# A change to a kernel

A Trainium2 kernel in raw Bass for eight cores. Each change is traced through the code before it is run; then its result is given, and at the end why.

## The inputs

From the reference program:

~~~python
D_MODEL = 2048
BATCH = 2
SEQ = 4096
DEPTH = 2
DEC_BATCH = 16
DEC_SEQ = 32
PAST_LEN = 1024
CHUNK = 64
N_MIXERS = 2
N_CONV_LAYERS = (DEPTH + N_MIXERS - 1) // N_MIXERS
N_ATTN_LAYERS = DEPTH // N_MIXERS
CONV_K = 31
N_HEADS = 32
N_KV_HEADS = 4
HEAD_DIM = 64
GROUP = N_HEADS // N_KV_HEADS
WINDOW = 128
N_BUCKETS = 32
MAX_DISTANCE = 128
D_FF = 5632
FFN_K = 3
EPS = 1e-6
NEG_INF = -1e30
ATTN_SCALE = HEAD_DIM ** -0.5
def setup_inputs(seed: int = 0) -> dict:
    key = jax.random.key(seed)
    ks = iter(jax.random.split(key, 40))
    D = D_MODEL
    win_cache = min(WINDOW, PAST_LEN)
    def nrm(shape, scale):
        return jax.random.normal(next(ks), shape, jnp.float32) * scale
    return {
        "x_prompt": nrm((BATCH, SEQ, D), 1.0),
        "x_sample": nrm((DEC_BATCH, DEC_SEQ, D), 1.0),
        "c_prompt": nrm((BATCH, D), 1.0),
        "c_sample": nrm((DEC_BATCH, D), 1.0),
        "cache_conv": nrm((N_CONV_LAYERS, DEC_BATCH, CONV_K - 1, D), 0.5),
        "cache_k": nrm((N_ATTN_LAYERS, DEC_BATCH, win_cache, N_KV_HEADS, HEAD_DIM), 1.0),
        "cache_v": nrm((N_ATTN_LAYERS, DEC_BATCH, win_cache, N_KV_HEADS, HEAD_DIM), 1.0),
        "cache_ffn": nrm((DEPTH, DEC_BATCH, FFN_K - 1, D_FF), 1.0),
        "w_mod": nrm((DEPTH, D, 6 * D), 0.5 * D ** -0.5),
        "b_mod": nrm((DEPTH, 6 * D), 0.02),
        "g_norm": 1.0 + nrm((DEPTH, 4, D), 0.05),
        "conv_w_in": nrm((N_CONV_LAYERS, D, 2 * D), D ** -0.5),
        "conv_b_in": nrm((N_CONV_LAYERS, 2 * D), 0.02),
        "conv_w_dw": nrm((N_CONV_LAYERS, CONV_K, D), CONV_K ** -0.5),
        "conv_b_dw": nrm((N_CONV_LAYERS, D), 0.02),
        "conv_ln_g": 1.0 + nrm((N_CONV_LAYERS, D), 0.05),
        "conv_ln_b": nrm((N_CONV_LAYERS, D), 0.02),
        "conv_w_out": nrm((N_CONV_LAYERS, D, D), D ** -0.5),
        "conv_b_out": nrm((N_CONV_LAYERS, D), 0.02),
        "attn_w_q": nrm((N_ATTN_LAYERS, D, N_HEADS * HEAD_DIM), D ** -0.5),
        "attn_w_k": nrm((N_ATTN_LAYERS, D, N_KV_HEADS * HEAD_DIM), D ** -0.5),
        "attn_w_v": nrm((N_ATTN_LAYERS, D, N_KV_HEADS * HEAD_DIM), D ** -0.5),
        "attn_w_o": nrm((N_ATTN_LAYERS, N_HEADS * HEAD_DIM, D), (N_HEADS * HEAD_DIM) ** -0.5),
        "attn_sinks": nrm((N_ATTN_LAYERS, N_HEADS), 0.5),
        "rel_bias": nrm((N_BUCKETS, N_HEADS), 0.3),
        "ffn_w_up": nrm((DEPTH, D, 2 * D_FF), D ** -0.5),
        "ffn_w_dw": nrm((DEPTH, FFN_K, D_FF), FFN_K ** -0.5),
        "ffn_b_dw": nrm((DEPTH, D_FF), 0.02),
        "ffn_w_down": nrm((DEPTH, D_FF, D), D_FF ** -0.5),
    }
~~~

## The kernel

This version passes the check below. Parts that the changes do not touch are left out, as marked.

~~~python
from contextlib import ExitStack
import numpy as np
import concourse.bass as bass
import concourse.mybir as mybir
from concourse.bass_utils import run_bass_kernel_spmd
F32 = mybir.dt.float32
BF16 = mybir.dt.bfloat16
AF = mybir.ActivationFunctionType
ALU = mybir.AluOpType
D = 2048
NCH = 16
DFF = 5632
NJ = 44
T = 1312
# ... lines 15 to 25 left out
MODG = {"start": [(0, b, b + 1) for p in range(8) for b in (8 + p, p)], "conv": [(0, 16, 40)], "ffn0": [(0, 40, 48), (1, 0, 40)], "ffn1": [(1, 40, 48)]}
# ... lines 27 to 31 left out
XW = 1400
# ... lines 33 to 39 left out
    def up(self, step, by=1):
        self.n += by
        self.at[step] = self.n
        return self.sem, by
# ... lines 44 to 47 left out
def _pv_layout():
    off = {}
    n = 0
    for name, cols in [("gnorm", 8 * 16), ("bmod", 2 * 96), ("cbin", 32), ("cwdw", 512), ("eye", 32), ("cbdw", 16),
                       ("lng", 16), ("lnb", 16), ("cbout", 16), ("fwdw", 2 * 3 * NJ), ("fbdw", 2 * NJ),
                       ("cT", 48), ("hm", 1), ("sink", 16)]:
# ... lines 54 to 56 left out
PVO, NV = _pv_layout()
# ... lines 58 to 113 left out
class Prog:
# ... lines 115 to 120 left out
    def dram(self):
        nc = self.nc
        I = lambda n, s: nc.dram_tensor(n, s, F32, kind="ExternalInput").ap()
# ... lines 124 to 126 left out
        self.cconv = I("cconv", [128, NCH, 2, 30])
        self.ck = I("ck", [128, 2, 2, 128])
        self.cv = I("cv", [128, 2, 256])
# ... lines 130 to 150 left out
    def alloc(self, ctx):
# ... lines 152 to 157 left out
        self.PV = sb("PV", [128, NV], F32)
# ... lines 159 to 162 left out
        self.SQ = [sb(f"SQ{i}", [128, 480], BF16) for i in range(NSQ)]
# ... lines 164 to 186 left out
        if ph == "in":
            return x, [], row[0:4], None, row[4]
        return x, row[0:4], row[4:6] + row[0:2], row[6], row[7]
    def z(self, t):
        a, b = RT[0][t]
        o, n = RO[0][t] + 16 * (b - a), b - a
        return self.Rb[:, 2 * o:2 * o + NCH * n].rearrange("p (c t) -> p c t", c=NCH)
    def conv_mem(self):
        R, Rb = self.R, self.Rb
        o = RO[0][0]
        self.XC, self.WD, self.UB, self.SIG = [], [], [], []
        for i in range(2):
            self.XC.append(Rb[:, 2 * o:2 * o + 4 * XW].rearrange("p (i t) -> p i t", i=4)); o += 2 * XW
        for i in range(2):
            self.WD.append(Rb[:, 2 * o:2 * o + 1024].rearrange("p (g m) -> p g m", m=32)); o += 512
        assert o <= RO[0][0] + 16 * 448
        o = RO[0][1]
        for i in range(2):
# ... lines 205 to 210 stand in the diff
        o = RO[0][2]
        w = T - 30
        self.S1, self.S2, self.MU = [R[:, o + k * w:o + (k + 1) * w] for k in range(3)]; o += 3 * w
        self.A = [R[:, o + k * 450:o + (k + 1) * 450] for k in range(3)]; o += 3 * 450
        self.ONESF = R[:, o:o + 128]; o += 128
        assert o <= RO[0][2] + 16 * 448
    def attn_mem(self):
        R, Rb = self.R, self.Rb
        o = 0
        def f32(n):
            nonlocal o
            v = R[:, o:o + n]
            o += n
            return v
        def b16(n):
            nonlocal o
            v = Rb[:, 2 * o:2 * o + n]
            o += (n + 1) // 2
# ... lines 229 to 253 left out
        self.S = [f32(4 * 194).rearrange("p (j c k) -> p j c k", j=2, c=2) for _ in range(4)]
# ... lines 255 to 278 left out
    def signals(self, ctx):
        for n in ("mm",
# ... lines 281 to 288 left out
                  "rstd",
                  "tn",
                  "res",
                  "modv",
                  "dg",
                  "u",
                  "ln",
                  "gc",
                  "hid",
                  "bt",
                  "kv",
                  "sb",
                  "mx",
                  "den",
                  "pt",
                  "pn",
                  "oo",
                  "d_be", "d_bw", "d_bt", "d_bs",
                  "pl",
                  "wu0", "wu1", "wu2", "wu3", "wu4",
# ... lines 309 to 314 stand in the diff
    def note(self, key):
        return self.notes[key] if self.known is None and key in self.notes else (self.known or {}).get(key, 0)
    def weight_plan(self):
        L = []
        def mods(stage, step=0, steps=1):
            for layer, b in _share(_mod_blocks(stage), step, steps):
                L.append((("mod", layer, b), self.w_mod[layer, b]))
        for p in range(8):
            mods("start", p, 8)
            if p == 0:
                L.append((("in", 0), self.w_in[0]))
# ... lines 326 to 332 stand in the diff
            if layer == 1:
                L.append((("k", 0), self.w_k[0]))
                L.append((("v", 0), self.w_v[0]))
                for b in range(8):
                    L.append((("q", b), self.w_q[b]))
                for b in range(8):
                    L.append((("o", b), self.w_o[b]))
            for j in range(NJ):
                L.append((("up", layer, j), self.w_up[layer, j]))
                if j >= HEAD:
                    mods(("ffn0", "ffn1")[layer], j - HEAD, NJ - HEAD)
            for i in range(NCH):
                for hh in range(2):
                    L.append((("down", layer, i, hh), self.w_down[layer, i, hh]))
        self.plan, self.plan_ix = [], {}
        seen, spans, was = {"u": 0, "d": 0}, [], None
        for k, (name, src) in enumerate(L):
            kind, size, n = ("d", 2816, 7) if name[0] == "down" else ("u", 4096, 5)
# ... lines 351 to 369 left out
    def pvc(self, name, col):
        o = PVO[name] + col
        return self.PV[:, o:o + 1]
    def pe(self, h):
        S, PS = self.sigs, self.PS
        mm, ev = S["mm"], S["ev"]
        occ = {}
        rot = {"ix": list(range(8)), "i": 0}
        sums = {}
# ... lines 379 to 401 left out
        def add_squares(ph, kind, t, c, w):
            if c == 0:
                take(("st", ph, kind, t), (S["root"], (kind, ph, t)), STB[t])
            h.wait_ge(*S["sq"]((ph, kind, t, c)))
            q = self.note(("sq", ph, kind, t, c))
            acc(("st", ph, kind, t, c), PS[STB[t]][:, 0:w], [(self.ONES[:, :], self.SQ[q][:, 0:w])], c == 0, c == NCH - 1)
        def x_squares(ph, t, n):
            a, b = W0[t] if ph == "in" else STEP[ph][2][t]
            for c in range(sums.get((ph, t), 0), n):
                add_squares(ph, "x", t, c, b - a)
            sums[ph, t] = max(n, sums.get((ph, t), 0))
        def mods(stage, step=0, steps=1):
            for layer, b in _share(_mod_blocks(stage), step, steps):
                k, wt = weights(("mod", layer, b))
                at = _mod_blocks(stage).index((layer, b))
                bi = MODB
                if stage == "start":
                    p = at // 2
                    bi = (4, 7)[p % 2]
                    if at % 2 == 0:
                        take(("mod", stage, p), (S["modv"], ("start", p)), bi)
                elif at == 0:
                    take(("mod", stage), (S["modv"], ("evac", stage)), MODB)
                for jj in range(2):
                    o = 3 * (2 * at + jj)
                    acc(("mod", layer, 2 * b + jj), PS[bi][:, o:o + 3],
                        [(wt[:, c, jj * 128:(jj + 1) * 128], self.SCB[:, c, :]) for c in range(NCH)])
                self.notes["last", k] = ("mod", layer, 2 * b + 1)
# ... lines 430 to 436 stand in the diff
                    for i in range(4):
                        x = h.matmul(PS[bi][32 * i:32 * i + 32, 0:b - a], lhsT=WD[:, i * 8 + g, :],
                                     rhs=X[:, i, a + 4 * g:b + 4 * g], start=(g == 0), stop=(g == 7))
                x.then_inc(*mm.up(("cv", c, n)))
        def proj(ph, src, ready, first=0, end=48, mine=None):
            for n in range(first, end):
                run, t, g = n // 24, n // 8 % 3, n % 8
                a, b = STEP[ph][2][t]
                i = 8 * run + g
                k, wt = weights((ph, i // 2))
                if run == 0 and g == 0 and ph == "o":
                    h.wait_ge(*ready(t))
                ii = i % 2
                if ph == "out" and n < 5:
                    if n == 0:
                        first_outputs()
                else:
                    bi = take((ph, i, t), (S["sq"], (ph, "p", t, i)), mine)
# ... lines 455 to 510 left out
        def up(layer, j, t):
            a, b = FT[layer][t]
            ph = ("out", "o")[layer]
            k, wt = weights(("up", layer, j))
            np2 = b - a + 2
            bg = take(("g", layer, j, t), (ev, ("g", layer, j, t)))
            acc(("g", layer, j, t), PS[bg][:, 0:np2], [(wt[:, c, 0:128], self.hh(layer, t)[:, c, :]) for c in range(NCH)])
            if j < HEAD and t == 1:
                x_squares(ph, 2, {2: 12, 3: 16}[j])
            bv = take(("v", layer, j, t), (S["hid"], (layer, j, t)))
            acc(("v", layer, j, t), PS[bv][:, 0:b - a],
                [(wt[:, c, 128:256], self.hh(layer, t, a, b)[:, c, :]) for c in range(NCH)])
            if t == 2:
                self.notes["last", k] = ("v", layer, j, t)
        def ffn(layer):
# ... lines 526 to 531 left out
            for j in range(HEAD, NJ):
                for t in range(3):
                    up(layer, j, t)
                mods(("ffn0", "ffn1")[layer], j - HEAD, NJ - HEAD)
# ... lines 536 to 624 left out
        def scores(u):
# ... lines 626 to 629 left out
            if jobs == (17,):
                h.wait_ge(*S["pl"]("ks"))
# ... lines 632 to 664 left out
        def weighted(u):
# ... lines 666 to 668 left out
            if u == 0:
                h.wait_ge(*S["pl"]("vz"))
# ... lines 671 to 707 left out
        h.wait_ge(*S["pl"]("ones"))
# ... lines 709 to 726 left out
            self.notes["last", k] = key
        for t in range(3):
            x_squares("in", t, NCH)
        h.wait_ge(*S["zz"]("scb"))
        use([0, 1, 2, 3, 5, 6])
        for p in range(8):
            mods("start", p, 8)
            if p > 0:
                first_rows(p - 1)
        first_rows(7)
        use([0, 1, 2, 3, 5, 6, 7])
        mods("conv", 0, NCH)
        for c in range(1, NCH):
            k, wt = weights(("in", c))
            for t, (a, b) in enumerate(W0):
                bg = take(("g", c, t), (S["sg"], (c, t)))
                acc(("g", c, t), PS[bg][:, 0:b - a], [(wt[:, kk, 128:256], self.h0(t)[:, kk, :]) for kk in range(NCH)])
# ... lines 744 to 751 stand in the diff
            lo, hi = a - 30, b - 30
            bi = take(("lsum", t), (S["ln"], ("mu", t)))
            h.wait_ge(*S["pl"](("acc", NCH - 2, t)))
            h.wait_ge(*ev(("cv", NCH - 1, t)))
            sq = self.SQ[self.note(("sq", "ln", NCH - 1, t))][:, 0:b - a]
            acc(("lsum", t), PS[bi][:, 0:b - a], [(self.ONESF, self.S1[:, lo:hi]), (self.ONES[:, :], self.z(t)[:, NCH - 1, :])])
            bi = take(("lsq", t), (S["ln"], ("var", t)))
            acc(("lsq", t), PS[bi][:, 0:b - a], [(self.ONESF, self.S2[:, lo:hi]), (self.ONES[:, :], sq)])
        use(range(5))
        proj("out", lambda t, c: self.z(t)[:, c, :], lambda t: S["zz"]((t, NCH - 1)))
        ffn(0)
        attn_proj()
        attention()
        ffn(1)
    def queries(self, b, ii, t, n):
        return self.Q[t][:, (2 * b + ii) % 8, n - (0, 5, 11)[t], :]
    def heads_out(self, b, lo, hi):
# ... lines 769 to 772 left out
    def act(self, h):
        S, PS = self.sigs, self.PS
        mm, ev, sq = S["mm"], S["ev"], S["sq"]
# ... lines 776 to 779 left out
        def next_sq(key, taken):
# ... lines 781 to 786 left out
            return self.SQ[q]
        def x_squares(ph, t, n):
            x = self.tile(ph, t)[0]
            w = x.shape[2]
            for c in range(done.get(("x", ph, t), 0), n):
                buf = next_sq((ph, "x", t, c), ("mm", ("st", ph, "x", t, c)))
# ... lines 793 to 798 left out
        def root(ph, kind, t):
            out = self.tile(ph, t)[3 if kind == "p" else 4]
            h.wait_ge(*mm(("st", ph, kind, t, NCH - 1)))
            h.activation(out=out, in_=PS[STB[t]][:, 0:out.shape[1]], func=AF.Sqrt, scale=1.0 / D, bias=EPS
                         ).then_inc(*S["root"].up((kind, ph, t)))
        def norm(ph, t, n):
# ... lines 805 to 811 left out
            TN = self.tile(ph, t)[2]
# ... lines 813 to 828 left out
        def output(ph, i, t, bias):
# ... lines 830 to 839 left out
            buf = next_sq((ph, "p", t, i), ("mm", ("st", ph, "p", t, i)))
# ... lines 841 to 866 left out
        def gate_out(layer, j, t):
            g, gs, _, npc = self.gate(layer, t)
            h.wait_ge(*mm(("g", layer, j, t)))
            if j:
                h.wait_ge(*S["gc"]((layer, j - 1, t)))
                if t == 2:
                    h.wait_ge(*S["pl"](("fst", layer, j - 1)))
# ... lines 874 to 878 left out
        def gelu(layer, j, t):
            cv = self.gate(layer, t)[2]
            h.wait_ge(*S["gc"]((layer, j, t)))
            h.activation(out=cv, in_=cv, func=AF.Gelu_apprx_tanh).then_inc(*S["gel"].up((layer, j, t)))
        def ffn(layer):
# ... lines 884 to 905 left out
                        gelu(layer, *last)
                    last = (j, t)
            gelu(layer, *last)
            ph = ("down0", "down1")[layer]
            h.wait_ge(*S["pl"](("fst", layer, NJ - 1)))
            for i in range(13):
                for t in range(3):
                    output(ph, i, t, 0.0)
            for t in range(3):
                for g in range(3):
                    output(ph, 13 + g, t, 0.0)
                    if g == 2:
                        root(ph, "p", t)
                    if layer == 0 and t == 1:
                        x_squares(ph, 0, SQ_0[3][g])
                        if g == 2:
                            root(ph, "x", 0)
                            norm(ph, 0, 4)
# ... lines 924 to 929 stand in the diff
                z = self.z(t)[:, c, :]
                src = bank(("cv", c, t))
                npc = min(b, TP) - a
                h.wait_ge(*mm(("cv", c, t)))
                if (c, t) == (12, 0):
                    h.wait_ge(*S["d_bw"]("bd"))
                h.activation(out=z[:, 0:npc], in_=src[:, 0:npc], func=AF.Identity, bias=bias)
                buf = next_sq(("ln", c, t), ("pl", ("acc", c, t)) if c < NCH - 1 else ("mm", ("lsq", t)))
                if t == 2:
                    new = src[:, npc:npc + 124].rearrange("p (s t) -> p s t", s=2)[:, :, 30:62]
                    h.activation(out=z[:, npc:npc + 64].rearrange("p (s t) -> p s t", s=2), in_=new, func=AF.Identity, bias=bias)
                    h.activation(out=buf[:, npc:npc + 64].rearrange("p (s t) -> p s t", s=2), in_=new, func=AF.Square, bias=bias)
                h.activation(out=buf[:, 0:npc], in_=src[:, 0:npc], func=AF.Square, bias=bias).then_inc(*ev.up(("cv", c, t)))
        def query(i, t):
            a, b = max(FT[0][t][0], 160), FT[0][t][1]
            src = bank(("q", i, t))[:, 0:b - a].rearrange("p (n q) -> p n q", q=64)
            out = self.Q[t][:, i % 8]
            h.wait_ge(*mm(("q", i, t)))
            h.wait_ge(*S["pl"](("q0", t)))
# ... lines 949 to 960 left out
            x.then_inc(*S["ex"].up(u))
        h.wait_ge(*S["d_pv"]("pv"))
        cT = self.PV[:, PVO["cT"]:PVO["cT"] + 48].rearrange("p (s c) -> p c s", s=3)
        h.activation(out=self.SCB[:, :, :], in_=cT, func=AF.Silu).then_inc(*S["zz"].up("scb"))
        for t in range(3):
            x_squares("in", t, NCH)
            root("in", "x", t)
        for p in range(8):
            for t in range(3):
                norm("in", t, 2 * p + 2)
        n = 0
        for c in range(NCH):
            for t, (a, b) in enumerate(W0):
                h.wait_ge(*mm(("g", c, t)))
                if n >= 2:
                    pc, pt = divmod(n - 2, 3)
                    h.wait_ge(*S["u"](("u", pc, pt) if pt < 2 else ("us", pc)))
# ... lines 978 to 984 stand in the diff
            h.wait_ge(*mm(("lsum", t)))
            h.activation(out=self.MU[:, a - 30:b - 30], in_=bank(("lsum", t))[:, 0:b - a], func=AF.Copy, scale=1.0 / D
                         ).then_inc(*S["ln"].up(("mu", t)))
        for t, (a, b) in enumerate(RT[0]):
            h.wait_ge(*S["ln"](("var", t)))
            h.activation(out=self.S2[:, a - 30:b - 30], in_=self.S1[:, a - 30:b - 30], func=AF.Sqrt, bias=EPS
                         ).then_inc(*S["root"].up(("ln", t)))
        silu(0, NCH)
        h.wait_ge(*S["d_out"]("ust"))
        proj("out", "cbout")
        ffn(0)
        h.wait_ge(*S["d_rs"](("down0", 0)))
        for t, (a, b) in enumerate(FT[0]):
            if t == 0:
                x_squares("down0", 1, NCH)
                root("down0", "x", 1)
            for kk in range(2):
# ... lines 1002 to 1014 left out
            if t == 2:
                h.wait_ge(*S["d_rs"](("down0", 1)))
# ... lines 1017 to 1028 left out
        h.wait_ge(*S["d_rs"](("down0", 2)))
        for u in range(len(ATTN)):
# ... lines 1031 to 1033 left out
            for n in _between(OFILL, u):
                if n == 0:
                    h.wait_ge(*S["d_out"](("vss1", 1)))
# ... lines 1037 to 1039 left out
    def dve(self, h):
        S, PS = self.sigs, self.PS
        mm, ev = S["mm"], S["ev"]
# ... lines 1043 to 1045 left out
        def rstd(ph, kind, t):
            st = self.tile(ph, t)[3 if kind == "p" else 4]
            h.wait_ge(*S["root"]((kind, ph, t)))
            h.reciprocal(out=st, in_=st).then_inc(*S["rstd"].up((kind, ph, t)))
        def norm(ph, t, n):
            x, _, TN, _, st = self.tile(ph, t)
            for c in range(done.get(("n", ph, t), 0), n):
# ... lines 1053 to 1056 left out
                h.tensor_tensor(out=TN[c % 4], in0=x[:, c, :], in1=st, op=ALU.mult).then_inc(*S["tn"].up((ph, t, c)))
            done["n", ph, t] = max(n, done.get(("n", ph, t), 0))
        def resid(ph, t, n):
            layer, kg, tiles, _ = STEP[ph]
            a, b = tiles[t]
            x, XS, _, st, _ = self.tile(ph, t)
# ... lines 1063 to 1068 left out
            for c in range(first, n + 1):
                if c < n:
                    for (lo, hi, s) in _seq_pieces(a, b):
                        y = h.scalar_tensor_tensor(out=x[:, c, lo - a:hi - a], in0=src[:, c, lo - a:hi - a],
                                                   scalar=self.DER[:, layer, kg, c, s:s + 1], in1=st[:, lo - a:hi - a],
                                                   op0=ALU.mult, op1=ALU.mult)
# ... lines 1075 to 1082 left out
        def derive(layer, which, gidx, kder, is_gate):
            g = self.PV[:, PVO["gnorm"] + (layer * 4 + gidx) * 16: PVO["gnorm"] + (layer * 4 + gidx + 1) * 16]
            gb = g.unsqueeze(2).broadcast_to([128, NCH, 3])
            src = self.MODT[:, layer, which * 16:(which + 1) * 16, :]
            dst = self.DER[:, layer, kder, :, :]
            if is_gate:
                x = h.tensor_tensor(out=dst, in0=src, in1=gb, op=ALU.mult)
            else:
                x = h.scalar_tensor_tensor(out=dst, in0=src, scalar=1.0, in1=gb, op0=ALU.add, op1=ALU.mult)
            x.then_inc(*S["modv"].up(("der", layer, kder)))
        def evac_mod(stage):
            at = 0
            h.wait_ge(*mm(("mod", MODG[stage][-1][0], 2 * MODG[stage][-1][2] - 1)))
            for layer, b0, b1 in MODG[stage]:
                lo, n = 2 * b0, 2 * (b1 - b0)
                o = PVO["bmod"] + layer * 96 + lo
                x = h.tensor_tensor(out=self.MODT[:, layer, lo:lo + n, :],
                                    in0=PS[MODB][:, at * 3:(at + n) * 3].rearrange("p (j s) -> p j s", s=3),
                                    in1=self.PV[:, o:o + n].unsqueeze(2).broadcast_to([128, n, 3]), op=ALU.add)
# ... lines 1102 to 1104 left out
        def gate_conv(layer, j, t):
            g, gs, cv, npc = self.gate(layer, t)
            gc = S["gc"]
            wo = PVO["fwdw"] + layer * 3 * NJ
            wk = [self.PV[:, wo + k * NJ + j: wo + k * NJ + j + 1] for k in range(3)]
            bo = self.PV[:, PVO["fbdw"] + layer * NJ + j: PVO["fbdw"] + layer * NJ + j + 1]
            h.wait_ge(*ev(("g", layer, j, t)))
            if t == 0:
                o = 222 - FT[layer][0][0] + 2
                h.tensor_scalar(out=g[:, o:o + 2], in0=g[:, o:o + 2], scalar1=self.pvc("hm", 0), scalar2=None, op0=ALU.mult
                                ).then_inc(*gc.up((layer, j, "hm")))
                h.wait_ge(*gc((layer, j, "hm")))
            parts = [([g[:, k:k + npc] for k in range(3)], cv[:, 0:npc])]
            if t == 2:
                h.wait_ge(*S["pl"](("pre", layer, j)))
                parts.append(([gs[:, :, k:k + 32] for k in range(3)], cv[:, npc:npc + 64].rearrange("p (s t) -> p s t", s=2)))
            if j:
                h.wait_ge(*S["hid"]((layer, j - 1, t)))
            for src, dst in parts:
                x = h.tensor_scalar(out=dst, in0=src[0], scalar1=wk[0], scalar2=bo, op0=ALU.mult, op1=ALU.add)
            x.then_inc(*gc.up((layer, j, t, 0)))
            h.wait_ge(*gc((layer, j, t, 0)))
            for src, dst in parts:
                x = h.scalar_tensor_tensor(out=dst, in0=src[1], scalar=wk[1], in1=dst, op0=ALU.mult, op1=ALU.add)
            x.then_inc(*gc.up((layer, j, t, 1)))
            h.wait_ge(*gc((layer, j, t, 1)))
            for src, dst in parts:
                x = h.scalar_tensor_tensor(out=dst, in0=src[2], scalar=wk[2], in1=dst, op0=ALU.mult, op1=ALU.add)
            x.then_inc(*gc.up((layer, j, t)))
        def hidden(layer, j, t):
            _, _, cv, _ = self.gate(layer, t)
            w = FT[layer][t][1] - FT[layer][t][0]
            if j == 0:
                h.wait_ge(*S["d_rs"]((("out", "o")[layer], t)))
            h.wait_ge(*S["gel"]((layer, j, t)))
            h.wait_ge(*mm(("v", layer, j, t)))
            h.tensor_tensor(out=self.hid(layer, t, j), in0=cv, in1=bank(("v", layer, j, t))[:, 0:w], op=ALU.mult
# ... lines 1142 to 1185 left out
        h.tensor_copy(out=self.BE[0:32, 0:255], in_=bank("be")[0:32, 0:255]).then_inc(*S["bt"].up("be"))
        h.wait_ge(*S["d_pv"]("pv"))
        for t in range(3):
            rstd("in", "x", t)
        ob = PVO["bmod"]
        for p in range(8):
            h.wait_ge(*mm(("mod", 0, 2 * p + 1)))
            for n, lo in ((2 * p, 16 + 2 * p), (2 * p + 1, 2 * p)):
                x = h.tensor_tensor(out=self.MODT[:, 0, lo:lo + 2, :],
                                    in0=PS[(4, 7)[p % 2]][:, 6 * n:6 * n + 6].rearrange("p (j s) -> p j s", s=3),
                                    in1=self.PV[:, ob + lo:ob + lo + 2].unsqueeze(2).broadcast_to([128, 2, 3]), op=ALU.add)
            x.then_inc(*S["modv"].up(("start", p)))
            h.wait_ge(*S["modv"](("start", p)))
            g = self.PV[:, PVO["gnorm"] + 2 * p:PVO["gnorm"] + 2 * p + 2].unsqueeze(2).broadcast_to([128, 2, 3])
            h.scalar_tensor_tensor(out=self.DER[:, 0, 0, 2 * p:2 * p + 2, :], in0=self.MODT[:, 0, 16 + 2 * p:18 + 2 * p, :], scalar=1.0,
                                   in1=g, op0=ALU.add, op1=ALU.mult).then_inc(*S["modv"].up(("first", p)))
            for t in range(3):
                norm("in", t, 2 * p + 2)
# ... lines 1204 to 1215 stand in the diff
                src = bank(("a", c, t))
                sig = self.SIG[(c * 3 + t) % 2]
                pb = min(b, TP)
                h.wait_ge(*mm(("a", c, t)))
                h.wait_ge(*S["sg"]((c, t)))
                h.scalar_tensor_tensor(out=U[:, 30 + a:30 + pb], in0=src[:, 0:pb - a], scalar=self.pvc("cbin", c), in1=sig[:, 0:pb - a],
                                       op0=ALU.add, op1=ALU.mult).then_inc(*u.up(("u", c, t)))
                if b > TP:
                    ps3 = src[:, TP - a:T - a].rearrange("p (s t) -> p s t", s=2)
                    sg3 = sig[:, TP - a:T - a].rearrange("p (s t) -> p s t", s=2)
                    h.scalar_tensor_tensor(out=samp[:, :, 30:62], in0=ps3, scalar=self.pvc("cbin", c), in1=sg3, op0=ALU.add, op1=ALU.mult)
                    h.scalar_tensor_tensor(out=self.USTATE[:, c, 0:30], in0=src[:, 1218 - a:TP - a], scalar=self.pvc("cbin", c),
                                           in1=sig[:, 1218 - a:TP - a], op0=ALU.add, op1=ALU.mult)
                    h.scalar_tensor_tensor(out=self.USTATE[:, c, 30:90].rearrange("p (s t) -> p s t", s=2), in0=ps3[:, :, 2:32],
                                           scalar=self.pvc("cbin", c), in1=sg3[:, :, 2:32], op0=ALU.add, op1=ALU.mult
                                           ).then_inc(*u.up(("us", c)))
# ... lines 1232 to 1237 stand in the diff
        ln = S["ln"]
        for t, (a, b) in enumerate(RT[0]):
            mu, var = self.MU[:, a - 30:b - 30], self.S1[:, a - 30:b - 30]
            h.wait_ge(*ln(("mu", t)))
            h.tensor_tensor(out=var, in0=mu, in1=mu, op=ALU.mult).then_inc(*ln.up(("mu2", t)))
            h.wait_ge(*mm(("lsq", t)))
            h.wait_ge(*ln(("mu2", t)))
            h.scalar_tensor_tensor(out=var, in0=bank(("lsq", t))[:, 0:b - a], scalar=1.0 / D, in1=var,
                                   op0=ALU.mult, op1=ALU.subtract).then_inc(*ln.up(("var", t)))
        for t, (a, b) in enumerate(RT[0]):
            w = b - a
            mu, z, rstd_t = self.MU[:, a - 30:b - 30], self.z(t), self.S2[:, a - 30:b - 30]
            h.wait_ge(*S["root"](("ln", t)))
            h.reciprocal(out=rstd_t, in_=rstd_t).then_inc(*ln.up(("r", t)))
            h.wait_ge(*ln(("r", t)))
            for c in range(NCH + 1):
                if c < NCH:
# ... lines 1255 to 1258 left out
                if c > 0:
                    A = self.A[(NCH * t + c - 1) % 3][:, 0:w]
                    h.wait_ge(*ln(("d", t, c - 1)))
                    h.tensor_tensor(out=A, in0=A, in1=rstd_t, op=ALU.mult).then_inc(*ln.up(("y", t, c - 1)))
# ... lines 1263 to 1267 left out
        h.tensor_scalar(out=self.KM[0:1, :], in0=self.PV[0:1, PVO["hm"]:PVO["hm"] + 1], scalar1=-1.0, scalar2=30000.0,
                        op0=ALU.add, op1=ALU.mult).then_inc(*bt.up("km"))
        h.wait_ge(*S["hn"](("down0", 1, NCH - 1)))
        h.wait_ge(*S["d_rs"](("down0", 1)))
# ... lines 1272 to 1278 left out
        for i in range(4):
            h.tensor_copy(out=self.ID[32 * i:32 * i + 32, 32 * i:32 * i + 32],
                          in_=self.PV[32 * i:32 * i + 32, PVO["eye"]:PVO["eye"] + 32])
        h.tensor_scalar(out=self.MR[0:1, :, :], in0=self.MR[0:1, :, :], scalar1=self.KM[0:1, 0:1], scalar2=None, op0=ALU.mult
# ... lines 1283 to 1293 left out
        h.wait_ge(*S["d_rs"](("down0", 2)))
# ... lines 1295 to 1323 left out
        def maximum(u):
            m, lo = len(ATTN[u][3]), 32 if ATTN[u][3] == (17,) else 0
            h.wait_ge(*S["sb"]((u, m - 1)))
            h.wait_ge(*S["pl"](("sink", u)))
            h.tensor_reduce(out=self.NM[u % 4][:, 0:2 * m].rearrange("p (j c) -> p j c", c=2), in_=self.S[u % 4][:, 0:m, :, lo:193],
                            axis=mybir.AxisListType.X, op=ALU.max, negate=True).then_inc(*S["mx"].up(u))
# ... lines 1330 to 1354 left out
    def pool(self, h):
        S, mm, pl = self.sigs, self.sigs["mm"], self.sigs["pl"]
# ... lines 1357 to 1367 left out
        def mods(stage, step=0, steps=1):
            for layer, b in _share(_mod_blocks(stage), step, steps):
                loads_to(("mod", layer, b))
        def ffn(layer):
            g, gs, _, npc = self.gate(layer, 2)
            for j in range(NJ):
                loads_to(("up", layer, j))
                if j == 0:
                    h.wait_ge(*S["hn"]((("out", "o")[layer], 2, NCH - 1)))
                    h.wait_ge(*S["d_cf"]("cf"))
                else:
                    h.wait_ge(*S["gc"]((layer, j - 1, 2)))
                h.tensor_copy(out=gs[:, :, 0:2], in_=self.CFFN[:, layer, j, :, :]).then_inc(*pl.up(("pre", layer, j)))
                h.wait_ge(*S["ev"](("g", layer, j, 2)))
                if layer == 1 and j == 0:
                    h.wait_ge(*S["d_out"]("fst0"))
                h.tensor_copy(out=self.FST[:, j, 0:2], in_=g[:, npc:npc + 2])
                h.wait_ge(*pl(("pre", layer, j)))
                h.tensor_copy(out=self.FST[:, j, 2:6].rearrange("p (s t) -> p s t", s=2), in_=gs[:, :, 32:34]
                              ).then_inc(*pl.up(("fst", layer, j)))
                if j >= HEAD:
                    mods(("ffn0", "ffn1")[layer], j - HEAD, NJ - HEAD)
# ... lines 1390 to 1392 left out
        def sums(c):
            for t, (a, b) in enumerate(RT[0]):
                s1, s2 = self.S1[:, a - 30:b - 30], self.S2[:, a - 30:b - 30]
                h.wait_ge(*S["ev"](("cv", c, t)))
                sq = self.SQ[self.note(("sq", "ln", c, t))][:, 0:b - a]
                if c == 0:
                    h.tensor_copy(out=s1, in_=self.z(t)[:, c, :])
                    h.tensor_copy(out=s2, in_=sq).then_inc(*pl.up(("acc", c, t)))
                else:
                    h.wait_ge(*pl(("acc", c - 1, t)))
                    h.tensor_tensor(out=s1, in0=s1, in1=self.z(t)[:, c, :], op=ALU.add)
                    h.tensor_tensor(out=s2, in0=s2, in1=sq, op=ALU.add).then_inc(*pl.up(("acc", c, t)))
        h.memset(self.ONES[:, :], 1.0).then_inc(*pl.up("ones"))
        h.wait_ge(*S["d_x1"](3))
        mods("start")
        loads_to(("in", 0))
        h.wait_ge(*S["tn"](("in", 2, NCH - 1)))
        h.memset(self.ONESF, 1.0)
# ... lines 1411 to 1430 stand in the diff
        loads_to(("k", 0))
        for t in range(2):
            h.wait_ge(*S["d_rs"](("down0", t)))
            h.wait_ge(*S["hn"](("down0", t, NCH - 1)))
            if t == 0:
                for q in range(2):
                    h.memset(self.Q[q], 0.0).then_inc(*pl.up(("q0", q)))
        h.memset(self.Q[2], 0.0).then_inc(*pl.up(("q0", 2)))
        h.memset(self.VE, 0.0)
        h.memset(self.VO, 0.0).then_inc(*pl.up("v0"))
        loads_to(("v", 0))
        loads_to(("q", 0))
        h.wait_ge(*S["ev"](("vt", 9)))
        h.wait_ge(*pl("v0"))
        h.tensor_copy(out=self.VE[0:64, :, :], in_=self.V[0:64, :, :]).then_inc(*pl.up("ve"))
        h.wait_ge(*pl("ve"))
        h.tensor_copy(out=self.VO[64:128, :, :], in_=self.V[64:128, 0:9, :]).then_inc(*pl.up("vz"))
        h.wait_ge(*S["d_ak"]("ak"))
        h.wait_ge(*S["d_rs"](("down0", 2)))
        h.wait_ge(*S["hn"](("down0", 2, NCH - 1)))
        h.wait_ge(*pl("vz"))
        h.tensor_copy(out=self.KS[:, :, :, 0:128], in_=self.CK[:, :, :, :])
        h.tensor_copy(out=self.VSC[:, :, :], in_=self.CVI[:, :, :])
        h.tensor_copy(out=self.KS[:, :, :, 128:160], in_=self.KT[:, :, TP - KEY0:T - KEY0].rearrange("p k (s t) -> p k s t", s=2)
                      ).then_inc(*pl.up("ks"))
        def sink(u):
            b = ATTN[u][2]
            return h.tensor_copy(out=self.S[u % 4][:, :, :, 192],
                                 in_=self.PV[:, PVO["sink"] + 2 * b:PVO["sink"] + 2 * b + 2].unsqueeze(1).broadcast_to([128, 2, 2]))
        for u in range(4):
            sink(u).then_inc(*pl.up(("sink", u)))
        for u in range(len(ATTN)):
# ... lines 1463 to 1467 left out
            h.tensor_tensor(out=self.P[u % 3][:, 0:m, :, lo:192], in0=self.S[u % 4][:, 0:m, :, lo:192],
                            in1=self.DEN[u % 4][:, 0:2 * m].rearrange("p (j c) -> p j c", c=2).unsqueeze(3).broadcast_to([128, m, 2, 192 - lo]),
                            op=ALU.mult).then_inc(*S["pn"].up(u))
            if u + 4 < len(ATTN):
                sink(u + 4).then_inc(*pl.up(("sink", u + 4)))
# ... lines 1473 to 1478 left out
    def sp(self, h):
        S, mm = self.sigs, self.sigs["mm"]
        out = S["d_out"]
        def old_rows(ph, t):
# ... lines 1483 to 1485 left out
            XS = self.tile(ph, t)[1]
# ... lines 1487 to 1495 left out
        def step(ph):
            for t, (a, b) in enumerate(STEP[ph][2]):
                if ph == "down0" and t == 2:
                    h.wait_ge(*S["hn"]((ph, 0, NCH - 1)))
                    h.wait_ge(*S["d_rs"]((ph, 0)))
# ... lines 1501 to 1503 left out
                h.dma_start(out=self.rs[ph][:, NCH * a:NCH * b].rearrange("p (c t) -> p c t", c=NCH), in_=self.tile(ph, t)[0]
                            ).then_inc(*S["d_rs"].up((ph, t), 16))
        def key_bias(kk):
            h.wait_ge(*S["d_bw"]("bd"))
            for f in range(2):
                src = bass.AP(self.bd.tensor, (16 * f + 8 * kk) * 64 * 256 + 63, [[255, 64], [64 * 256, 8], [1, 192]])
                h.dma_start(out=self.BT[64 * f:64 * f + 64, :, :], in_=src).then_inc(*S["d_bt"].up((kk, f), 16))
        def sample_bias(kk):
            for f in range(2):
                for s in range(2):
                    src = bass.AP(self.bd.tensor, (16 * f + 8 * kk) * 64 * 256 + 63, [[255, 32], [64 * 256, 8], [1, 160]])
                    o = 64 * f + 32 * s
                    h.dma_start(out=self.BS[o:o + 32, :, :], in_=src).then_inc(*S["d_bs"].up((kk, 2 * f + s), 16))
        h.dma_start(out=self.PV[:, :], in_=self.pvec).then_inc(*S["d_pv"].up("pv", 16))
        h.dma_start(out=self.EB[0:32, :], in_=self.ebase).then_inc(*S["d_be"].up("eb", 16))
        h.dma_start(out=self.RB[0:32, :], in_=self.relb).then_inc(*S["d_be"].up("rb", 16))
        for t, (a, b) in enumerate(W0):
            x, w = self.tile("in", t)[0], b - a
            for q in range(4):
                h.dma_start(out=x[:, 4 * q:4 * q + 4, :],
# ... lines 1524 to 1529 stand in the diff
            h.wait_ge(*S["u"](("hm", c)))
            h.wait_ge(*S["pl"](("samp", c)))
# ... lines 1532 to 1538 stand in the diff
            if c == 2:
                h.wait_ge(*S["bt"]("be"))
                h.dma_start(out=self.bd[:, :, 0:255], in_=self.BE[0:32, 0:255].unsqueeze(1).broadcast_to([32, 64, 255])
                            ).then_inc(*S["d_bw"].up("bd", 16))
        h.wait_ge(*S["u"](("us", NCH - 1)))
        h.dma_start(out=self.o_ust, in_=self.USTATE[:, :, :]).then_inc(*out.up("ust", 16))
        step("out")
        h.wait_ge(*S["pl"](("fst", 0, NJ - 1)))
        h.dma_start(out=self.o_fst[:, 0, :, :], in_=self.FST[:, :, :]).then_inc(*out.up("fst0", 16))
        step("down0")
        h.wait_ge(*S["hn"](("down0", 1, NCH - 1)))
        h.wait_ge(*S["d_rs"](("down0", 1)))
        sample_bias(0)
        h.wait_ge(*S["hn"](("down0", 2, NCH - 1)))
        h.wait_ge(*S["d_rs"](("down0", 2)))
        h.dma_start(out=self.CK[:, :, :, :], in_=self.ck).then_inc(*S["d_ak"].up("ck", 16))
        h.dma_start(out=self.CVI[:, :, :], in_=self.cv).then_inc(*S["d_ak"].up("ak", 16))
        h.wait_ge(*S["d_ak"]("ak"))
# ... lines 1557 to 1575 left out
        h.wait_ge(*S["pl"](("fst", 1, NJ - 1)))
# ... lines 1577 to 1656 left out
def _prep_core(inp, core):
# ... lines 1658 to 1661 left out
    X = np.zeros((T, D), np.float32)
    if seg > 0:
        X[0:HALO] = xp[s0 - HALO:s0]
    X[HALO:TP] = xp[s0:s0 + NREAL]
    X[TP:T] = f("x_sample")[2 * core:2 * core + 2].reshape(64, D)
    m = {}
    x3 = X.T.reshape(NCH, 128, T).transpose(1, 0, 2)
    m["xin"] = np.concatenate([x3[:, :, a:b].reshape(128, -1) for a, b in W0], axis=1)
    pv = np.zeros((128, NV), np.float32)
    def put(name, arr):
        arr = np.asarray(arr, np.float32).reshape(128, -1)
        pv[:, PVO[name]:PVO[name] + arr.shape[1]] = arr
# ... lines 1674 to 1678 left out
    put("cwdw", w.reshape(8, 4, NCH, 4, 32).transpose(1, 4, 2, 3, 0))
    put("eye", np.tile(np.eye(32, dtype=np.float32), (4, 1)))
# ... lines 1681 to 1688 left out
    pv[:, PVO["hm"]] = 1.0 if seg > 0 else 0.0
# ... lines 1690 to 1696 left out
    cc = f("cache_conv")[0, 2 * core:2 * core + 2]
    m["cconv"] = np.ascontiguousarray(cc.reshape(2, 30, NCH, 128).transpose(3, 2, 0, 1))
    ck = f("cache_k")[0, 2 * core:2 * core + 2]
    m["ck"] = np.ascontiguousarray(ck.reshape(2, 128, 2, 128).transpose(3, 2, 0, 1))
    cv = f("cache_v")[0, 2 * core:2 * core + 2]
    m["cv"] = np.ascontiguousarray(cv.reshape(2, 128, 256).transpose(1, 0, 2))
# ... lines 1703 to 1754 left out
~~~

## The check

Each version is built for the chip and then run in the instruction-level simulator with its race detector on. The run must end, and the outputs must be finite and agree with the reference within bounds. A version can fail by a data race, a semaphore race, a deadlock, NaN or inf, wrong values, a read of memory that it has not written, or a refusal by the build. The simulator fills memory that was never written with NaN and refuses most reads of bytes that still belong to an earlier tile.

## Change 1, to the kernel above

~~~diff
--- before.py
+++ after.py
@@ -205,6 +205,7 @@
             self.UB.append(Rb[:, 2 * o:2 * o + UW]); o += UW // 2
         for i in range(2):
             self.SIG.append(R[:, o:o + 512]); o += 512
+        self.CC01 = self.SQ[1][:, 0:240].bitcast(F32).rearrange("p (c s t) -> p c s t", c=2, s=2)
         self.USTATE = R[:, o:o + NCH * 90].rearrange("p (c t) -> p c t", c=NCH); o += NCH * 90
         self.CCONV = R[:, o:o + NCH * 60].rearrange("p (c s t) -> p c s t", c=NCH, s=2); o += NCH * 60
         assert o <= RO[0][1] + 16 * 384
@@ -309,6 +310,7 @@
                   "wd0", "wd1", "wd2", "wd3", "wd4", "wd5", "wd6",
                   "d_pv", "d_x0", "d_x1", "d_x2", "d_cf", "d_cc", "d_ak", "d_rs", "d_out",
                   "xc0", "xc1",
+                  "xa0", "xa1",
                   "xs0", "xs1", "xs2", "xs3"):
             self.sigs[n] = Sig(ctx.enter_context(self.nc.semaphore(n)),
                                None if self.counted is None else self.counted[n])
@@ -326,7 +328,10 @@
         for c in range(NCH):
             if c > 0:
                 L.append((("in", c), self.w_in[c]))
-            mods("conv", c, NCH)
+            if c == 2:
+                mods("conv", 1, NCH)
+            if c != 1:
+                mods("conv", c, NCH)
         for b in range(8):
             L.append((("out", b), self.w_out[b]))
         for layer in range(2):
@@ -430,7 +435,8 @@
         def conv(c):
             X, WD = self.XC[c % 2], self.WD[c % 2]
             h.wait_ge(*S["dg"](c))
-            h.wait_ge(*S[f"xc{c % 2}"]((c, 15)))
+            h.wait_ge(*S[f"xc{c % 2}"]((c, 7)))
+            h.wait_ge(*S[f"xa{c % 2}"]((c, 15)))
             for n, (a, b) in enumerate(CVT):
                 bi = take(("cv", c, n), (ev, ("cv", c, n)))
                 for g in range(8):
@@ -744,8 +750,12 @@
                 ba = take(("a", c, t), (S["u"], ("u", c, t) if t < 2 else ("us", c)))
                 acc(("a", c, t), PS[ba][:, 0:b - a], [(wt[:, kk, 0:128], self.h0(t)[:, kk, :]) for kk in range(NCH)])
             self.notes["last", k] = ("a", c, t)
-            conv(c - 1)
-            mods("conv", c, NCH)
+            if c == 2:
+                conv(0)
+                mods("conv", 1, NCH)
+            if c >= 2:
+                conv(c - 1)
+                mods("conv", c, NCH)
         conv(NCH - 1)
         use(range(8))
         for t, (a, b) in enumerate(RT[0]):
@@ -924,6 +934,16 @@
                     if layer == 0 and t == 2:
                         norm(ph, 0, NORM_0[3][g])
                         x_squares(ph, 1, SQ_1[3][g])
+        def shifted(c):
+            h.wait_ge(*S["u"](("hm", c)))
+            h.wait_ge(*S["pl"](("samp", c)))
+            if c >= 2:
+                h.wait_ge(*mm(("cv", c - 2, 2)))
+            U, X = self.UB[c % 2], self.XC[c % 2]
+            for i in range(2, 4):
+                for j in range(4):
+                    h.dma_start(out=X[32 * j:32 * j + 32, i, :], in_=U[32 * i:32 * i + 32, j:j + XW]
+                                ).then_inc(*S[f"xa{c % 2}"].up((c, 4 * i + j), 16))
         def conv_out(c):
             bias = self.pvc("cbdw", c)
             for t, (a, b) in enumerate(CVT):
@@ -978,7 +998,10 @@
                 h.activation(out=self.SIG[n % 2][:, 0:b - a], in_=bank(("g", c, t))[:, 0:b - a], func=AF.Sigmoid,
                              bias=self.pvc("cbin", 16 + c)).then_inc(*S["sg"].up((c, t)))
                 n += 1
-            if c > 0:
+            shifted(c)
+            if c == 2:
+                conv_out(0)
+            if c >= 2:
                 conv_out(c - 1)
         conv_out(NCH - 1)
         for t, (a, b) in enumerate(RT[0]):
@@ -1204,12 +1227,8 @@
         u = S["u"]
         for c in range(NCH):
             if c >= 2:
-                h.wait_ge(*mm(("cv", c - 2, 2)))
-            taps = self.PV[:, PVO["cwdw"] + 32 * c:PVO["cwdw"] + 32 * (c + 1)].unsqueeze(2).broadcast_to([128, 32, 32])
-            eye = self.PV[:, PVO["eye"]:PVO["eye"] + 32].unsqueeze(1).broadcast_to([128, 32, 32])
-            h.tensor_tensor(out=self.WD[c % 2][:, :, :], in0=taps, in1=eye, op=ALU.mult).then_inc(*S["dg"].up(c))
-            if c >= 2:
-                h.wait_ge(*S[f"xc{c % 2}"]((c - 2, 15)))
+                h.wait_ge(*S[f"xc{c % 2}"]((c - 2, 7)))
+                h.wait_ge(*S[f"xa{c % 2}"]((c - 2, 15)))
             U = self.UB[c % 2]
             samp = U[:, 30 + TP:30 + TP + 124].rearrange("p (s t) -> p s t", s=2)
             for t, (a, b) in enumerate(W0):
@@ -1232,6 +1251,11 @@
             h.wait_ge(*u(("u", c, 0)))
             h.tensor_scalar(out=U[:, 30 + 194:30 + 224], in0=U[:, 30 + 194:30 + 224], scalar1=self.pvc("hm", 0), scalar2=None,
                             op0=ALU.mult).then_inc(*u.up(("hm", c)))
+            if c >= 2:
+                h.wait_ge(*mm(("cv", c - 2, 2)))
+            taps = self.PV[:, PVO["cwdw"] + 32 * c:PVO["cwdw"] + 32 * (c + 1)].unsqueeze(2).broadcast_to([128, 32, 32])
+            eye = self.PV[:, PVO["eye"]:PVO["eye"] + 32].unsqueeze(1).broadcast_to([128, 32, 32])
+            h.tensor_tensor(out=self.WD[c % 2][:, :, :], in0=taps, in1=eye, op=ALU.mult).then_inc(*S["dg"].up(c))
         evac_mod("conv")
         derive(0, 2, 1, 1, True)
         derive(0, 4, 2, 2, False)
@@ -1411,20 +1435,28 @@
         for i in range(2):
             h.memset(self.UB[i][:, 0:30], 0.0)
             h.memset(self.UB[i][:, UW - 2:UW], 0.0)
-        h.wait_ge(*S["d_cc"]("cc"))
+        h.wait_ge(*S["d_cc"]("c01"))
         for c in range(NCH):
             if c > 0:
                 loads_to(("in", c))
             if c >= 2:
-                h.wait_ge(*S[f"xc{c % 2}"]((c - 2, 15)))
+                h.wait_ge(*S[f"xc{c % 2}"]((c - 2, 7)))
+                h.wait_ge(*S[f"xa{c % 2}"]((c - 2, 15)))
             samp = self.UB[c % 2][:, 30 + TP:30 + TP + 124].rearrange("p (s t) -> p s t", s=2)
-            h.tensor_copy(out=samp[:, :, 0:30], in_=self.CCONV[:, c, :, :]).then_inc(*pl.up(("samp", c)))
-            mods("conv", c, NCH)
+            if c == 2:
+                h.wait_ge(*S["d_cc"]("cc"))
+            past = self.CC01[:, c, :, :] if c < 2 else self.CCONV[:, c, :, :]
+            h.tensor_copy(out=samp[:, :, 0:30], in_=past).then_inc(*pl.up(("samp", c)))
+            if c == 2:
+                mods("conv", 1, NCH)
+            if c != 1:
+                mods("conv", c, NCH)
             if c >= 2:
                 sums(c - 2)
-        h.wait_ge(*S["xc1"]((NCH - 1, 15)))
+        sums(14)
+        h.wait_ge(*S["xc1"]((NCH - 1, 7)))
+        h.wait_ge(*S["xa1"]((NCH - 1, 15)))
         loads_to(("out", 0))
-        sums(14)
         for b in range(8):
             loads_to(("out", b))
         ffn(0)
@@ -1524,6 +1556,8 @@
                             in_=self.xin[:, NCH * a + 4 * q * w:NCH * a + 4 * (q + 1) * w].rearrange("p (c t) -> p c t", c=4)
                             ).then_inc(*S[f"d_x{t}"].up(q, 16))
         h.dma_start(out=self.CFFN[:, :, :, :, :], in_=self.cffn).then_inc(*S["d_cf"].up("cf", 16))
+        h.wait_ge(*mm(("st", "in", "x", 2, NCH - 1)))
+        h.dma_start(out=self.CC01, in_=self.cconv[:, 0:2, :, :]).then_inc(*S["d_cc"].up("c01", 16))
         h.wait_ge(*S["tn"](("in", 1, NCH - 1)))
         h.dma_start(out=self.CCONV[:, :, :, :], in_=self.cconv).then_inc(*S["d_cc"].up("cc", 16))
         for c in range(NCH):
@@ -1532,7 +1566,7 @@
             if c >= 2:
                 h.wait_ge(*mm(("cv", c - 2, 2)))
             U, X = self.UB[c % 2], self.XC[c % 2]
-            for i in range(4):
+            for i in range(2):
                 for j in range(4):
                     h.dma_start(out=X[32 * j:32 * j + 32, i, :], in_=U[32 * i:32 * i + 32, j:j + XW]
                                 ).then_inc(*S[f"xc{c % 2}"].up((c, 4 * i + j), 16))
~~~

### Trace

1. Hunks in order.
- `CC01`: fp32 view of `SQ[1][:, 0:240]`, 120 words, shaped [128,2,2,30].
- Two new semaphores, `xa0` and `xa1`.
- Weight plan: the conv mod block of c=1 moves behind `in 2`.
- PE `conv`: waits on `xc (c,7)` and `xa (c,15)`.
- PE loop: `conv(0)` and mods 1 move to c=2.
- ACT `shifted(c)`: issues half of the shifted copies into `XC`; `conv_out(0)` moves to c=2.
- DVE: the `WD` build moves to the end of the trip, and the U guard becomes two waits.
- Pool: waits `d_cc` at `c01`, reads `CC01` for c<2, waits `cc` at c=2; `sums(14)` moves earlier.
- SP: new DMA of `CC01` on `d_cc`; the copy loop shrinks to i in 0..1.

2. `CC01` shape and legality. 240 bf16 are 480 bytes, or 120 fp32, and 2·2·30 = 120. `SQ` is 480 bf16 wide, so the view fits. The DMA copies fp32 to fp32, so there is no cast and SP may issue it. Pool copies fp32 from SBUF into the bf16 `samp`, with no PSUM operand. This is legal.

3. Could the DMA overwrite squares still in use? SP waits `mm(("st", "in", "x", 2, NCH - 1))`, the last input-square matmul. PE matmuls complete in order per the Trainium skill's TensorE page, and each read follows its ACT write, so every earlier `SQ` reader is done.

4. Could ACT write `SQ[1]` before Pool has read `CC01`? ACT's next square is in `conv_out(0)`, now at c=2. Before that ACT runs `shifted(0)`, `shifted(1)` and `shifted(2)`, each with `h.wait_ge(*S["pl"](("samp", c)))`. Pool's copies from `CC01` increment `samp 0` and `samp 1`, so both reads precede the overwrite. With the old placement, `conv_out(0)` at c=1 would also have followed `shifted(1)`. The reuse is ordered.

5. `xa`/`xc` counts. `shifted` has i=2,3 and j=0..3: eight copies, 128 per chunk, last key 4·3+3 = 15. SP has i=0,1: eight copies, last key 7. Each wait takes a batch's last key, and the batch for c+2 is issued only after `mm(("cv", c, 2))`, which follows PE's waits for both batches of c. No later increment can fill an earlier total: for `xa0`, 128 belongs to c=0, 256 to c=2, and so on.

6. `XC` and `UB` reuse. ACT and SP both wait cv(c-2,2) before overwriting X. DVE and Pool wait both semaphores for c-2 before overwriting U. The removed DVE wait on cv(c-2,2) ahead of the `WD` build reappears directly before it in its new place. It was not needed for U, whose readers are the DMAs. After the loop Pool waits `xc1` and `xa1` for c=15; for c=14, PE's own conv waits cover the readers.

7. Deadlock, first trips. At c=0, ACT emits sg(0,0..2), then `shifted(0)` waits hm(0). DVE reaches hm(0) from a(0,t) and sg(0,t), neither behind `shifted(0)`. Pool gives samp(0) after c01. At c=1 the pattern repeats, with no conv on PE. At c=2 DVE waits xc0/xa0 of chunk 0, already issued, produces u(2) and hm(2), then waits cv(0,2) for `dg(2)`. PE runs g(2), a(2), `conv(0)`, mods 1, `conv(1)`. The six conv banks out of seven held occupants freed by sg or u no later than c=2, so neither conv waits for ACT's `conv_out`. ACT's `shifted(2)` waits cv(0,2), which comes, then evacuates 0 and 1.

8. Middle and last trips. At c=3 PE's six g/a takes reach cv(0,*) and cv(1,*) banks, drained by ACT at c=2. Pool `sums(0)` needs ev(cv,0,t), which needs `samp(2)`, and Pool has already issued that. At the end `sums(14)` needs conv_out(14), after `shifted(15)`, which needs samp(15); Pool passed that first. The bodies of `loads_to` and `next_sq` are left out, but the plan order (in1, in2, mod1, mod2, in3) equals the order on PE and Pool. No cycle appears in the printed lines.

9. `d_cc`. SP now issues `S["d_cc"].up("c01", 16)`, target 16, then `up("cc", 16)`, target 32. Pool waits `h.wait_ge(*S["d_cc"]("c01"))`, i.e. at least 16, then `cc` at least 32. Can cc's increments meet the first wait? What stands between the issues is `h.wait_ge(*S["tn"](("in", 1, NCH - 1)))`. That signal is DVE's normalisation of input tile 1, which depends on x, the root and `mod` weights and on nothing from `CC01`. Does another consumer of c01 precede it? Pool's `d_cc` wait is the only one, and it follows Pool's own wait on `tn` (in,2,15), which is later than cc's condition. Hence cc can be in flight while c01 is still outstanding.

10. Does the shared SP queue close it? The Trainium skill's DMA page says completion is not FIFO per issuing engine, and that two in-flight DMAs sharing one semaphore can let a wait pass before the first has landed. A wait of 16 can therefore be satisfied by increments of cc, or by a mix. Formerly `d_cc` had a single printed increment and one wait, so the hazard is new. In simulated time c01 is issued many matmuls earlier and would normally land first, so values would come out right; the ordering itself is absent.

11. Comparison within the kernel: `d_ak` carries two DMAs, but its printed waits take only the total. `xc`, `xa` and the weight semaphores `wu0`..`wu4` are split per slot. The intermediate wait on `d_cc` is the exceptional one. Whether `d_rs` has an intermediate wait with a second DMA outstanding turns on left-out lines.

12. Weighing. Buffers, banks, counts and the wait cycle close. The open item is the `c01` wait, which the increment of `cc` can also meet because nothing orders c01's completion before cc's issue. A race detector should report this as a semaphore race. A resulting data race on `CC01` is its consequence and ranks second. The forecast is a failure at the `d_cc` wait, with the chance of a pass resting on the detector treating same-queue DMAs as ordered.

Verdict before the run: it fails with a semaphore race (chance of passing: 25 in 100).

### Result

The version failed with a semaphore race.

~~~text
SemaphoreRace: Pool (I-37609) waits for semaphore $148 d_cc >= 16, which can be met by SP (I-39262) (incremented it to 16) and also by SP (I-39264) (incremented it to 32): on hardware the wait may pass after either.
~~~

## Trying a fix

Steps 9 and 10 found this: Pool's `d_cc` >= 16 is the `c01` wait, met by SP (I-39262) for `c01` or SP (I-39264) for `cc`. A repair can order `cc` after `c01` has landed; an SP wait does so without a new semaphore.

~~~diff
--- before.py
+++ after.py
@@ -1560,4 +1560,5 @@
         h.dma_start(out=self.CC01, in_=self.cconv[:, 0:2, :, :]).then_inc(*S["d_cc"].up("c01", 16))
         h.wait_ge(*S["tn"](("in", 1, NCH - 1)))
+        h.wait_ge(*S["d_cc"]("c01"))
         h.dma_start(out=self.CCONV[:, :, :, :], in_=self.cconv).then_inc(*S["d_cc"].up("cc", 16))
         for c in range(NCH):
~~~

SP issues `cc` only after all 16 counts of `c01`, so every increment towards 32 follows those that Pool's wait counted. The new wait depends only on a DMA already issued and adds no cycle. The totals stay 16 and 32. What remains is a second fault hidden by the first, likely in the reordered convolution, its bank reuse or the left-out bodies of `loads_to` and `next_sq`; the printed orders close, so a pass is expected. Chance of passing: 83 in 100.

The patched version passed the check.

The run confirms that one SP wait is enough for this check; the patched version was not run on a chip. The patch cures the fault and keeps the whole change. It gives up the overlap of the `CC01` and `CCONV` loads, and SP may stand at the wait. Mending it at the increment and Pool's wait, with a semaphore for `CC01` alone, would keep that overlap. The forecast's remark on `loads_to` and `next_sq` rested on left-out lines.

## Why change 1 failed

For a wait for at least a count, an increment that it does not count is safe when it is ordered after the wait, or after the increments that the wait counted. The Trainium skill's DMA page supplies the chip's side: a chip could pass the wait early, and Pool would copy stale bytes into `samp`; not run. Before the change, the printed lines had one DMA on this semaphore and a wait for its total.

The trace in hindsight. The forecast was right. Steps 9 and 10 decided it, and both hold.

Recounted: 240 bf16 are 480 bytes or 120 words; eight copies per half per chunk give 128; the last keys are 7 and 15. All hold.

Step 8 rested on the left-out `loads_to` and `next_sq`, and step 11 left `d_rs` open. If the left-out `take` goes round the seven banks in order, step 8's six takes at c=3 reach the bank of `("a", 2, 2)` and not that of `("cv", 1, 2)`; its conclusion stands. Step 11 is wrong to call the intermediate wait on `d_cc` the exceptional one: ACT's `h.wait_ge(*S["d_out"]("ust"))` also waits for less than its semaphore's total. There the next DMA, `fst0`, is issued only after work that ACT does after that wait, so the order exists. The patched version keeps every line of the change and adds one wait, so the check accepts the reuse of `SQ[1]`, the split copies and the delayed `conv(0)` together; none was tested alone. The data race on `CC01` that step 12 ranked second would have followed from the shared semaphore, and the run of the patched version reports none.

To carry over. When a change adds a DMA on a semaphore that already counts another, check that the first wait's count cannot be reached by the second DMA in place of the first: either the wait takes the total, or the second is issued only after the first has landed or after the wait has passed, or each has its own semaphore.
